# A change to a kernel

A Trainium2 kernel in raw Bass. Each change is traced through the code before it is run; then its result is given, and at the end why.

## The inputs

From the reference program:

~~~python
D_MODEL = 1024
BATCH = 1
SEQ = 512
DEPTH = 1
CHUNK = 64
HEAD_DIM = 64
D_A = 384
HEADS_A = D_A // HEAD_DIM
D_B = 256
HEADS_B = D_B // HEAD_DIM
D_C = 384
HEADS_C = D_C // HEAD_DIM
D_MIX = D_A + D_B + D_C
IN_COLS = 2 * D_A + 3 * D_B + 2 * D_C
CONV_A_WIDTH = 31
CONV_B_WIDTH = 3
SG_BLOCK = 128
PEER_HEADS = 8
D_KEY = 256
N_KEYS = 128
N_EXPERTS = N_KEYS * N_KEYS
TOPK = 16
PEER_BLOCK = 128
PLE_DIM = 256
EPS = 1e-6
D_MIX_2 = D_MODEL
SB_HEADS = 8
SB_HEAD_DIM = 64
SB_WIDTH = SB_HEADS * SB_HEAD_DIM
POOL_WINDOWS = (2, 4, 8, 16)
POOL_GROUPS = len(POOL_WINDOWS)
POOL_WIDTH = D_MIX_2 - SB_WIDTH
POOL_GROUP_DIM = POOL_WIDTH // POOL_GROUPS
IN_PROJ_COLS = 3 * SB_WIDTH + POOL_WIDTH
Q_BLOCK = 128
N_MEM = 256
MEM_HEADS = 4
MEM_HEAD_DIM = D_MODEL // MEM_HEADS
N_EXPERTS_2 = 32
TOP_K = 4
D_FF = D_MODEL
SWIGLU_LIMIT = 7.0
SWIGLU_ALPHA = 1.702
MOE_BLOCK = 128
RMS_EPS = 1e-5
_drawn_inputs = setup_inputs
def setup_inputs(seed=0):
    out = dict(first_inputs(seed))
    for name, value in second_inputs(seed + 1).items():
        if name != "x":
            out[name + "_2"] = value
    return out
def setup_inputs(seed=0):
    import zlib
    import numpy as np
    out = dict(_drawn_inputs(seed))
    spreads = {}
    factors = {'ln_c_b': 2.682,
     'g_mem_q_2': 2.695,
     'b_expert_in_2': 8.0,
     'b_expert_out_2': 8.0,
     'ln_a_b': 2.706,
     'g_ple': 2.695,
     'g_ffn': 3.083}
    for name, (base, spread) in spreads.items():
        noise = np.random.default_rng([zlib.crc32(name.encode()), seed]).standard_normal(out[name].shape)
        drawn = base * np.exp(spread * noise) if base else spread * noise
        out[name] = jnp.asarray(drawn.astype(out[name].dtype))
    for name, factor in factors.items():
        out[name] = (out[name] * factor).astype(out[name].dtype)
    return out
~~~

## The kernel

This version passes the check below. Parts that the changes do not touch are left out, as marked.

~~~python
from contextlib import ExitStack
from itertools import chain
import numpy as np
import concourse.bass as bass
from concourse import mybir
ALU = mybir.AluOpType
ACT = mybir.ActivationFunctionType
F32 = mybir.dt.float32
BF16 = mybir.dt.bfloat16
F16 = mybir.dt.float16
I32 = mybir.dt.int32
U32 = mybir.dt.uint32
AX = mybir.AxisListType.X
P = 128
S = 512
D = 1024
NT = S // P
KD = D // P
NC = 512
D_A, D_B, D_C = 384, 256, 384
TA, TB, TC = D_A // P, D_B // P, D_C // P
# ... lines 22 to 25 left out
PH = 8
NK = 128
TOPK = 16
# ... lines 29 to 40 left out
CHUNK = 4096
# ... lines 42 to 97 left out
def build(nc, t, out):
    ctx = ExitStack()
    with ctx:
        def sb(name, shape, dt=F32):
            return ctx.enter_context(nc.sbuf_tensor(name, shape, dt))
        def sem(name):
            return ctx.enter_context(nc.semaphore(name))
        arena = sb("arena", [P, 9 * CHUNK])
        wring = [arena[:, i * CHUNK:(i + 1) * CHUNK] for i in range(4)]
        tok = arena[:, 4 * CHUNK:5 * CHUNK].rearrange("p (t d) -> p t d", t=NT)
# ... lines 108 to 115 left out
        bank = ctx.enter_context(nc.psum_tensor("banks", [P, 8, NC], F32))
        def const(name, lo=0, hi=None):
            o, w = _C[name]
            return cst[:, o + lo:o + (w if hi is None else hi)]
        def param(name, lo=0, hi=None):
# ... lines 121 to 123 left out
        xn_dram = nc.dram_tensor("ffn_rows", (S, D), F32).ap()
        moe_dram = nc.dram_tensor("moe_rows", (S, D), F32).ap()
        y_dram = nc.dram_tensor("expert_rows", (OVER_AT + NBO * 64, D), F32).ap()
# ... lines 127 to 137 left out
        def steps(eng, labels):
            s = Steps(at[eng], labels)
            at[eng] = s.end()
            return s
        def cols(w, lo, n=NC, k=KD):
# ... lines 143 to 149 left out
        nth = [place[0:i + 1].count(place[i]) for i in range(len(chunks))]
# ... lines 151 to 158 left out
        def over(x, n, p=P):
            return x.rearrange("p (g o) -> p g o", o=1).to_broadcast([p, x.shape[1], n])
# ... lines 161 to 214 left out
        def region(lo, n):
            return X[:, lo:lo + n]
# ... lines 217 to 236 left out
        VAL, GATE, BG, CG, XB, U = 0, TA, 2 * TA, 2 * TA + TB, 2 * TA + 2 * TB, 2 * TA + 3 * TB
# ... lines 238 to 325 left out
        rows = region(0, NT * D).rearrange("p (t d) -> p t d", t=NT)
# ... lines 327 to 453 left out
        def mixer_tensor(eng):
# ... lines 455 to 468 left out
            def mix(i):
                for tt in range(NT):
                    for half in range(2):
                        hd = 2 * i + half
# ... lines 473 to 492 left out
            for c in range(TA):
                nc.tensor.matmul(bank[:, 4 + c, 0:S - P], const("bones"), zT[:, GATE + c, OTHERS], start=True, stop=True).then_inc(pe_done, 1)
        def mixer_gpsimd(eng):
# ... lines 496 to 504 left out
            dst = [zT[:, CG:CG + TB, :], zT[:, XB:XB + TB, :], yb_t]
            for k in range(WB):
                for c in range(TB):
                    w = param("conv_b_w", c * WB + k, c * WB + k + 1)
                    eng.tensor_scalar(dst[k][:, c, :], yb_in[:, c, k:k + S], w, None, ALU.mult).then_inc(pool_done, 1)
            for k in range(1, WB):
                for c in range(TB):
# ... lines 512 to 514 left out
                    eng.tensor_tensor(dst[0][:, c, :], dst[0][:, c, :], dst[k][:, c, :], ALU.add).then_inc(pool_done, 1)
            for c in range(TB):
                eng.wait_ge(pool_done, mixer_po["s", WB - 1, c])
                eng.tensor_tensor(mixT[:, TA + c, :], dst[0][:, c, :], zT[:, BG + c, :], ALU.mult).then_inc(pool_done, 1)
# ... lines 519 to 524 stand in the diff
        Q_PAIRS = [(1, 0, 1), (3, 1, 1), (5, 2, 1), (7, 3, 1), (9, 4, 1), (11, 5, 1), (13, 8, 0), (14, 9, 0), (15, 6, 1), (17, 7, 1),
                   (19, 10, 0), (20, 11, 0), (21, 8, 1), (23, 9, 1), (25, 12, 0), (26, 13, 0), (27, 10, 1), (29, 14, 0), (30, 15, 0),
# ... lines 527 to 529 left out
        def ends_block(c):
            return max(i for i, (g, _, _) in enumerate(STEPS_Q) if g // 4 == c) + 1
# ... lines 532 to 537 left out
        ki = region(o + 32, 2 * TOPK).bitcast(U32).rearrange("p (two k) -> p two k", two=2)
        kf = region(o + 64, 2 * TOPK).rearrange("p (two k) -> p two k", two=2)
        cv = region(o + 96, TOPK)
        ci = region(o + 112, TOPK).bitcast(U32)
        cq = region(o + 128, 2 * TOPK).bitcast(U32)
        cf = region(o + 160, 2 * TOPK)
# ... lines 544 to 551 stand in the diff
        iota16 = const("iota", 0, TOPK).rearrange("p (o i) -> p o i", o=1).to_broadcast([P, 2 * TOPK, TOPK])
# ... lines 553 to 566 stand in the diff
                return nc.vector.max(v[:, 0:8], src)
            if i == 1:
                return nc.vector.max_index(ix[:, 0:8], v[:, 0:8], src)
            if i == 2:
                return nc.vector.match_replace(src, v[:, 0:8], src, LOWEST)
            if i == 3:
# ... lines 573 to 584 stand in the diff
        at["top"] = 0
        TOP = {}
# ... lines 587 to 599 stand in the diff
        def steps_by(n):
# ... lines 601 to 614 stand in the diff
        gelu_done = sem("gelu_done")
        acts_done = sem("acts_done")
        diag_done = sem("diag_done")
        row_added = sem("row_added")
        h_added = sem("h_added")
# ... lines 620 to 633 left out
        sum_bank = [0, 2, 0, 0]
# ... lines 635 to 637 left out
        for i, (pair, _, rest) in enumerate(Q_PAIRS):
# ... lines 639 to 659 left out
        def split_biases(eng):
# ... lines 661 to 667 left out
            eng.wait_ge(pool_done, po["mid"])
            eng.tensor_tensor(B, B, bh, ALU.subtract).then_inc(pool_done, 1)
# ... lines 670 to 685 stand in the diff
        W = 2 * P
        MU = KD * W
        TILES = [(0, 1), (2,), (3,)]
        PASSES = len(TILES)
# ... lines 690 to 711 left out
        for j, unit in enumerate(unit_order):
# ... lines 713 to 727 left out
        WS = [len(x) * P for x in TILES]
# ... lines 729 to 747 left out
        WIDTH = [[W, P], [P, P, P], [P, P, P, P]]
# ... lines 749 to 895 left out
        mid_pe, mid_act, mid_dve, mid_pool = sem("mid_pe"), sem("mid_act"), sem("mid_dve"), sem("mid_pool")
# ... lines 897 to 940 left out
        class Aside:
            def __init__(self, work):
                self.work = work
                self.due = next(work, None)
            def upto(self, pair):
                while self.due is not None and self.due <= pair:
                    self.due = next(self.work, None)
            def rest(self):
                while self.due is not None:
                    self.due = next(self.work, None)
# ... lines 951 to 957 left out
        def due_of(name, s):
            return T[late_pass(s) if name in ("o2", "n3", "mq", "ma") else s].get(name, 256)
        def unit_due(name, s, u, j=1):
# ... lines 961 to 967 stand in the diff
        pT_in = sem("pT_in")
        wpool_in = sem("wpool_in")
        moe_rows_out = sem("moe_rows_out")
        searched = {}
# ... lines 972 to 977 stand in the diff
            return [x[:, i, :] for i in tiles_of(s)]
        def mid_square(eng, name, s, src, junk, ready, eps_col):
            c, n = norm_col(name, s), len(TILES[s])
            yield due_of(name, s)
            for i in range(n):
                for w in ready[i]:
                    eng.wait_ge(*w)
                nc.scalar.activation(junk[i], src[i], ACT.Square, accum_out=stat[:, c + i:c + i + 1])\
                  .then_inc(mid_act, did("act", (name + "q", s, i)))
            eng.wait_ge(*when("act", (name + "q", s, n - 1)))
            nc.scalar.activation(stat[:, c + n:c + 2 * n], stat[:, c:c + n], ACT.Sqrt, scale=1.0 / D, bias=const("eps", eps_col, eps_col + 1))\
              .then_inc(mid_act, did("act", (name + "d", s)))
# ... lines 990 to 1027 left out
        def product(eng, name, s, u, src, by_token, ready):
            use, unit = (name, s, u), (name, late_pass(s) if name in ("o2", "mq", "mo") else s, u)
            b = None
            width = W if by_token else WS[s]
            for j in range(len(TILES[s]) if by_token else 2):
                if j == 0 or len(TILES[s]) > 1:
                    yield unit_due(name, s, u, j)
                if j == 0:
                    for w in ready:
                        eng.wait_ge(*w)
                    eng.wait_ge(unit_in[unit_at[unit][0]], unit_at[unit][1])
                    b = begin(eng, use)
                w = unit_view(unit)
                for k in range(KD):
                    dst = bank[:, b, j * width:(j + 1) * width]
# ... lines 1043 to 1054 left out
        def mid_sp(sp):
# ... lines 1056 to 1059 left out
            def token_side(s):
                lo = TILES[s][0] * P
                sp.dma_start(pT[s], t["p_T"].rearrange("(k p) s -> p k s", p=P)[:, :, lo:lo + WS[s]]).then_inc(pT_in, 16)
            def store_rows(s):
                for i, tt in enumerate(TILES[s]):
                    sp.wait_ge(*when("dve", ("n4s", s, i)))
                    sp.dma_start(moe_dram[tt * P:(tt + 1) * P, :], rows2[s][:, i, :]).then_inc(moe_rows_out, 16)
            gains(t["g_final"].rearrange("(o d) -> o d", o=1))
# ... lines 1068 to 1073 stand in the diff
                    sp.wait_ge(*when("pe", read_last(unit_before[unit])))
                else:
                    sp.wait_ge(row_added, NT * GK)
                    sp.wait_ge(dot_done, NT * GK)
# ... lines 1078 to 1088 stand in the diff
                if unit == ("pg", s, 1) and s:
                    sp.wait_ge(*when("pe", ("pool", s - 1, 3)))
                    token_side(s)
                if unit == ("in2", LAST, 7):
# ... lines 1093 to 1117 left out
        def mid_gpsimd(eng, s):
# ... lines 1119 to 1122 left out
            if s == 0:
                eng.wait_ge(top, all_searched)
# ... lines 1125 to 1131 left out
            for g, win in enumerate(WINS):
                src = uT[s][:, g, :]
                step_ = 1
                for i in range(g + 1):
                    steps_ += 1
                    yield due + steps_ // 2
                    dst = pl[s][i % 2]
                    lo = 2 * step_ - 1
# ... lines 1140 to 1143 left out
                    src = dst
# ... lines 1145 to 1147 left out
                dst = pooled[s][:, g, :]
# ... lines 1149 to 1168 left out
        def kv_act(eng):
            junk = region(8192, 2 * D)
            yield from mid_square(eng, "nm", 0, mem_row, [of_k(junk[:, i * D:(i + 1) * D], 4) for i in range(2)],
                                  [[(mem_in, 16 * TM), (s_done, N_Q)], []], 1)
            for u in range(8):
                yield unit_due("kv", 0, u) + 1
                eng.wait_ge(*when("pe", ("kv", 0, u)))
                dst = kmT[:, 2 * u:2 * u + 2, :] if u < 4 else vm[:, :, (u - 4) * W:(u - 3) * W]
# ... lines 1177 to 1187 left out
        def early_pe(eng, s):
# ... lines 1189 to 1215 left out
            def sums_of(g):
# ... lines 1217 to 1219 left out
                for at_ in range(2):
                    for i in range(n):
                        for j in range(i, n):
                            dst = bank_part(s, b, at_, i)[:, WIDTH[s][i] - WIDTH[s][j]:]
# ... lines 1224 to 1226 left out
            def result_of(g):
# ... lines 1228 to 1230 left out
                for i in range(n):
                    for at_, hd in enumerate((2 * g, 2 * g + 1)):
                        r = hd % 2 * HD
                        lo = WS[s] - WIDTH[s][i]
# ... lines 1235 to 1284 left out
            for ks in (range(4, KD), range(4)):
# ... lines 1286 to 1288 left out
                for u in range(4):
                    unit = ("o2", s, u)
# ... lines 1291 to 1298 left out
        def scores_pe(eng, s):
            for j in range(2 * len(TILES[s])):
# ... lines 1301 to 1305 left out
                for e in range(2):
                    hd = 2 * hh + e
# ... lines 1308 to 1311 left out
        def turned_prob_pe(eng, s):
            for hd in range(MH):
# ... lines 1314 to 1317 left out
                for mt in range(TM):
                    for i in tiles_of(s):
                        lo = mt * WS[s] + i * P
# ... lines 1321 to 1362 left out
                yield from product(eng, "mo", s, u, xT_[s], True, ready)
            yield from mid_turn(eng, "n4", s, row_part(rows2[s]))
# ... lines 1365 to 1371 stand in the diff
                    eng.wait_ge(dot_done, 2 * GK)
                eng.wait_ge(*when("pe", ("pg", s, u)))
                nc.scalar.activation(gates2[s][:, :, u * W:(u + 1) * W], by_rows(("pg", s, u)), ACT.Tanh, scale=0.5)\
                  .then_inc(mid_act, did("act", ("pg", s, u)))
            yield from mid_square(eng, "f", s, hs, junk, [[when("dve", ("ha", s, i))] for i in tiles_of(s)], 0)
            yield from mid_square(eng, "n2", s, hs, junk, [[when("dve", ("fs", s, i))] for i in tiles_of(s)], 1)
            for u in range(8):
                yield unit_due("in2", s, u) + 1
                if u == 0 and s == 0:
                    eng.wait_ge(top, searched[2])
# ... lines 1382 to 1385 left out
                dst = (q2[s][:, 2 * u:2 * u + 2, :] if u < 2 else Ks[s][:, 2 * u - 4:2 * u - 2, :] if u < 4
# ... lines 1387 to 1389 left out
            def softplus(g):
# ... lines 1391 to 1398 left out
                nc.scalar.activation(x, x, ACT.Ln, bias=const("ones", 0, 1)).then_inc(mid_act, did("act", ("ln", s, g)))
# ... lines 1400 to 1458 left out
        def copies_act(eng, kind, s):
            for k in (1, 3):
                yield due_of("ma", s) + (5 if kind == "pt" else 7) + k // 2
                eng.wait_ge(*when("pe", (kind, s, k)))
                dst = (nT if kind == "pt" else xT_)[s][:, 2 * k:2 * k + 2, :]
# ... lines 1464 to 1487 left out
        def add_unit(eng, s, use):
            eng.wait_ge(*when("pe", use))
            hv = h[:, TILES[s][0]:TILES[s][-1] + 1, use[2] * W:(use[2] + 1) * W]
            nc.vector.tensor_tensor(hv, hv, by_rows(use), ALU.add).then_inc(mid_dve, did("dve", use))
        def early_dve(eng, s):
            hs, rows_ = rows_of_h(s), each_row(rows1[s], s)
            yield from mid_scale(eng, "n1", s, hs, rows_, False)
            yield from mid_turned(eng, "n1", s, param("g_ple"), nT[s])
            for i in tiles_of(s):
                yield due_of("e", s) + 1
                for n in range(2):
                    eng.wait_ge(*when("pe", ("e", s, i, n)))
                    if i == 0 and n == 0:
                        eng.wait_ge(*when("act", ("pg", s, 3)))
# ... lines 1502 to 1526 left out
                nc.vector.tensor_tensor(diagonals(s, x), diagonals(s, x), below(s), ALU.mult).then_inc(mid_dve, did("dve", ("mk", s, g)))
# ... lines 1528 to 1533 stand in the diff
                eng.wait_ge(*when("dve", ("t1", s, g)))
# ... lines 1535 to 1555 left out
            if s == 0:
                eng.wait_ge(top, all_searched)
# ... lines 1558 to 1605 left out
        def copies_dve(eng, kind, s):
            for k in (0, 2):
                yield due_of("ma", s) + (5 if kind == "pt" else 7) + k // 2
                eng.wait_ge(*when("pe", (kind, s, k)))
                dst = (nT if kind == "pt" else xT_)[s][:, 2 * k:2 * k + 2, :]
# ... lines 1611 to 1650 left out
        with nc.Block() as block:
            @block.sync
            def _(sp):
                mixer_sync(sp)
                sp.wait_ge(dve_done, projection.dv["scale", NT - 1])
                sp.dma_start(xn_dram[P:S, :].rearrange("(t p) d -> p t d", p=P), rows[:, 1:NT, :]).then_inc(rows_out, 16)
                for c in range(2):
# ... lines 1658 to 1665 stand in the diff
                mixer_gpsimd(eng)
                between = Aside(chain(mid_gpsimd(eng, 0), mid_gpsimd(eng, 1)))
# ... lines 1668 to 1675 stand in the diff
                            eng.wait_ge(pe_done, projection.pe["p", 3, 0])
                        elif place_of[n] in (2, 3, 5):
                            eng.wait_ge(pe_done, projection.pe["p", 3, 1])
                        elif place_of[n] in (6, 7):
                            eng.wait_ge(q_done, ends_block(2))
                        elif place_of[n] == 8:
                            eng.wait_ge(top, searched[0])
# ... lines 1683 to 1691 left out
            def _(eng):
                def find(tt, hd):
                    at_ = TOP["head", tt, hd]
                    for j in range(NBEST):
                        for i in range(2):
                            g = 2 * hd + i
                            src = scores[:, row_of(tt), g, :]
                            if j:
                                eng.wait_ge(top, at_["half", i, j - 1])
                            else:
                                eng.wait_ge(s_copied, scored_by(tt, g))
                            best_step(j, src, kv[:, i, :], ki[:, i, :]).then_inc(top, 1)
                            yield
                    eng.wait_ge(top, at_["half", 1, NBEST - 1])
                    nc.vector.tensor_copy(kf, ki).then_inc(top, 1)
                    yield
                    nc.vector.tensor_tensor(c2, kv[:, 0, :].rearrange("p (i o) -> p i o", o=1).to_broadcast([P, TOPK, TOPK]),
                                            kv[:, 1, :].rearrange("p (o j) -> p o j", o=1).to_broadcast([P, TOPK, TOPK]), ALU.add)\
                      .then_inc(top, 1)
                    yield
                    for j in range(NBEST):
                        eng.wait_ge(top, at_["best", j - 1] if j else at_["cand"])
# ... lines 1714 to 1721 stand in the diff
                    yield
                    nc.vector.tensor_scalar(cq[:, TOPK:2 * TOPK], ci, 15, None, ALU.bitwise_and).then_inc(top, 1)
                    yield
                    eng.wait_ge(top, at_["and"])
                    nc.vector.tensor_copy(cf, cq).then_inc(top, 1)
                    yield
                    eng.wait_ge(top, at_["cf"])
                    nc.vector.tensor_tensor(hot3, over(cf, TOPK), iota16, ALU.is_equal).then_inc(top, 1)
                    yield
                    eng.wait_ge(top, at_["hot"])
                    nc.vector.tensor_tensor(hot4, hot4, kf.rearrange("p two (o i) -> p two o i", o=1)
                                            .to_broadcast([P, 2, TOPK, TOPK]), ALU.mult).then_inc(top, 1)
                    yield
                    eng.wait_ge(top, at_["pick"])
# ... lines 1736 to 1741 stand in the diff
                        g, lo = q // 2, q % 2
                        src = slice(g * HALF, (g + 1) * HALF)
                        nc.vector.scalar_tensor_tensor(out=spread[lo * HALF:(lo + 1) * HALF, :, g], in0=ef[src, lo * 8:lo * 8 + 8],
                                                       scalar=float(NK), in1=ef[src, TOPK + lo * 8:TOPK + lo * 8 + 8],
                                                       op0=ALU.mult, op1=ALU.add).then_inc(top, 1)
                        yield
                def weigh(tt, h0, h1):
                    at_ = TOP["gates", tt, h0, h1]
                    eng.wait_ge(exps, batches.index(("gates", tt, h0, h1)) + 1)
                    nc.vector.tensor_reduce(sm[:, h0:h1], ce[:, h0:h1, :], AX, ALU.add).then_inc(top, 1)
                    yield
                    eng.wait_ge(top, at_["sum"])
# ... lines 1754 to 1759 stand in the diff
                        src = slice(g * HALF, (g + 1) * HALF)
                        nc.vector.tensor_tensor(spread[lo * HALF:(lo + 1) * HALF, :, :, g], ce[src, h0:h1, lo * 8:lo * 8 + 8],
                                                over(sm[src, PH + h0:PH + h1], 8, HALF), ALU.mult).then_inc(top, 1)
                        yield
                def search(items):
                    for item in items:
                        if item[0] == "head":
                            yield from find(item[1], item[2])
                        else:
                            yield from weigh(item[1], item[2], item[3])
# ... lines 1770 to 1779 stand in the diff
                projection.add(eng, 0, 1)
                projection.scale(eng, 0)
# ... lines 1782 to 1796 left out
                    pass
                projection.out(eng, 3)
# ... lines 1799 to 1810 stand in the diff
                        if tt and k == (2 if sum_bank[tt] == sum_bank[tt - 1] else 6):
                            add_tile(tt - 1)
                        if n % PAIR:
                            between.upto(n // PAIR)
# ... lines 1815 to 1818 left out
            def _(eng):
                def exponentials(item):
                    _, tt, h0, h1 = item
                    eng.wait_ge(top, TOP["head", tt, h1 - 1]["sub"])
                    part = ce[:, h0:h1, :].rearrange("p h k -> p (h k)")
                    nc.scalar.activation(part, part, ACT.Exp).then_inc(exps, 1)
                def copy_q(i):
                    g, t0, t1 = STEPS_Q[i]
                    eng.wait_ge(q_done, i + 1)
                    nc.scalar.activation(qT[i % 2][:, t0 * P:t1 * P], bank[:, 4 + i % 2, t0 * P:t1 * P], ACT.Copy).then_inc(q_copied, 1)
                def copy_s(i):
# ... lines 1830 to 1834 left out
                    nc.scalar.activation(scores[:, rows_, g, :], bank[:, 6 + i % 2, :].rearrange("p (t k) -> p t k", t=NT)[:, rows_, :],
                                         ACT.Copy).then_inc(s_copied, 1)
# ... lines 1837 to 1855 left out
                def aside(pair):
                    for what, i in q_pairs.get(pair, []):
# ... lines 1858 to 1860 left out
                            copy_s(i)
                exp_at = {}
# ... lines 1863 to 1881 stand in the diff
                                             scale=gates[:, n + i:n + i + 1]).then_inc(acts_done, 1)
                    for i in range(PAIR):
# ... lines 1884 to 1894 stand in the diff
                between.rest()
                Aside(last_act(eng)).rest()
            @block.tensor
            def _(eng):
# ... lines 1899 to 1960 left out
                between = Aside(chain(kv_pe(eng), early_pe(eng, 0), early_pe(eng, 1), together_pe(eng)))
                for pair in range(NT * GK // PAIR):
# ... lines 1963 to 1975 stand in the diff
                    between.upto(pair)
                between.rest()
                Aside(last_pe(eng)).rest()
# ... lines 1979 to 2018 left out
        def small(lo, n, dt=F32, rows_=P):
# ... lines 2020 to 2028 left out
        hot = sb("hot", [3 * NE, NE], BF16)
# ... lines 2030 to 2040 left out
        GB, UB, YB, HB, XB = (0, 2), (1, 3), (4, 3), (5, 0), 6
# ... lines 2042 to 2103 left out
        with nc.Block() as block:
            @block.sync
            def _(sp):
                for s, p in enumerate(ORDER):
# ... lines 2108 to 2113 left out
                    for c in range(6):
# ... lines 2115 to 2126 left out
                        src = ew[c, :, :] if s == 0 else ew[bass.ds(e6 + c, 1), :, :].rearrange("o p n -> p (o n)")
# ... lines 2128 to 2160 left out
            def _(eng):
# ... lines 2162 to 2182 left out
                def tiles(nrows):
                    width = D * nrows // P
# ... lines 2185 to 2191 left out
                def transpose_act(i, q):
                    for j in range(2):
                        lo = (2 * q + j) * P
                        mm = nc.tensor.transpose(bank[:, HB[q], lo:lo + P], act_[i][:, lo:lo + P], ident)
                    mm.then_inc(h_t[i], 1)
                def into(b_, r0, nrows, c, w):
                    for k in range(4):
                        for tile, lo, width in tiles(nrows):
                            mm = nc.tensor.matmul(bank[tile, b_, 0:width], xT[:, c % 2 * 4 + k, r0:r0 + nrows],
                                                  w[:, k * D + lo:k * D + lo + width], start=c % 2 == 0 and k == 0, stop=False,
                                                  skip_group_check=True)
                    return mm
                def out_of(i, nrows, c, w, ks=range(4)):
                    nj = 8 * nrows // P
                    hv = hT[i].rearrange("p (j m) -> p j m", j=4)
# ... lines 2207 to 2220 left out
                for s, p in enumerate(ORDER):
                    w = [slot(placed(s, c)) for c in range(6)]
                    one_hot = hot[:, p:p + 1].to_broadcast([3 * NE, 64])
                    nth = [s + 1, seconds[s] + 1]
# ... lines 2225 to 2382 left out
                    V(nc.vector.tensor_tensor(oh[:, i, :, :], over(tf[:, i, 0:EK], NE), over_t(const("iota", 0, NE)), ALU.is_equal))
# ... lines 2384 to 2421 left out
                V(nc.vector.tensor_tensor(rowhot, line(const("iota"), NPAIR, P), over(rowa, P), ALU.is_equal))
                V(nc.vector.tensor_tensor(poshot, line(const("iota", 0, NE), NPAIR, NE), over(psel, NE), ALU.is_equal))
                eng.wait_ge(dve_done, dv["poseq"])
                ph4 = poshot.rearrange("p (t k) b -> p t (k b)", t=NT)
                V(nc.vector.tensor_tensor(ph4, ph4, over(const("tok"), EK * NE), ALU.mult))
                V(nc.vector.tensor_tensor(grid, line(pos, NE, NE), over(const("iota", 0, NE), NE), ALU.is_equal))
# ... lines 2428 to 2430 left out
                V(nc.vector.tensor_tensor(grid, grid, line(const("iota", 0, NE), NE, NE), ALU.mult))
# ... lines 2432 to 2435 left out
                V(nc.vector.tensor_scalar(hot[:, :], posf[0:3 * NE, :], cst[0:3 * NE, _C["emod"][0]:_C["emod"][0] + 1], None,
                                          ALU.is_equal))
# ... lines 2438 to 2442 left out
                V(nc.vector.tensor_tensor(oge, over(spare, MAXO), line(const("iota", 0, MAXO), NE, MAXO), ALU.is_gt))
# ... lines 2444 to 2459 left out
                V(nc.vector.tensor_tensor(qge, over(r64, MAXO - 1), line(const("iota", 1, MAXO), NPAIR, MAXO - 1), ALU.is_ge))
# ... lines 2461 to 2466 left out
                V(nc.vector.tensor_tensor(rowhot2, line(const("iota", 0, 64), NPAIR, 64), over(r2, 64), ALU.is_equal))
                eng.wait_ge(dve_done, dv["blk2s"])
                V(nc.vector.tensor_tensor(blkhot2, line(const("iota", 0, NBO), NPAIR, NBO), over(b2sel, NBO), ALU.is_equal))
                eng.wait_ge(dve_done, dv["blkeq"])
                bh4 = blkhot2.rearrange("p (t k) b -> p t (k b)", t=NT)
                V(nc.vector.tensor_tensor(bh4, bh4, over(const("tok"), EK * NBO), ALU.mult))
# ... lines 2473 to 2482 left out
                V(nc.vector.tensor_tensor(grid, line(bend2, NBO, NE), over(const("iota", 0, NBO), NE), ALU.is_le))
# ... lines 2484 to 2531 left out
                    nc.vector.tensor_scalar(hot2[:, :], cst[0:3 * NE, _C["emod"][0]:_C["emod"][0] + 64],
                                            blk2f[0:3 * NE, bass.ds(b, 1)], None, ALU.is_equal).then_inc(hot2_ready, 1)
# ... lines 2534 to 2639 left out
~~~

## The check

Each version is built for the chip and then run in the instruction-level simulator with its race detector on. The run must end, and the outputs must be finite and agree with the reference within bounds. A version can fail by a data race, a semaphore race, a deadlock, NaN or inf, wrong values, a read of memory that it has not written, or a refusal by the build. The simulator fills memory that was never written with NaN and refuses most reads of bytes that still belong to an earlier tile.

## Change 1, to the kernel above

~~~diff
--- before.py
+++ after.py
@@ -519,6 +519,8 @@
         GK = PH * TOPK
         PAIR = 2
         HALF = P // 2
+        BLOCK = P // 4
+        HT = GK // 2
         scores = region(0, NT * HH * NK).rearrange("p (t g k) -> p t g k", t=NT, g=HH)
         qT = [region(10240 + i * S, S) for i in range(2)]
         AHEAD = HH // 2
@@ -544,8 +546,10 @@
         ef = region(o + 192, 2 * TOPK)
         sm = region(o + 224, 2 * PH)
         ce = region(o + 256, PH * TOPK).rearrange("p (h k) -> p h k", h=PH)
-        cand = region(o + 512, TOPK * TOPK)
-        hot = region(o + 768, 2 * TOPK * TOPK)
+        hot = region(o + 512, 2 * TOPK * TOPK)
+        spare3 = sb("spare3", [P, 3 * D // 2])
+        cand = spare3[:, 992:992 + TOPK * TOPK]
+        which = spare3[:, 1248:1248 + TOPK]
         c2 = cand.rearrange("p (i j) -> p i j", i=TOPK)
         hot3 = hot.rearrange("p (c i) -> p c i", i=TOPK)
         hot4 = hot.rearrange("p (two c i) -> p two c i", two=2, i=TOPK)
@@ -553,14 +557,16 @@
         picked = sb("picked", [P, 2 * NT * GK])
         gates = picked[:, 0:NT * GK]
         eidx = picked[:, NT * GK:2 * NT * GK].bitcast(I32)
-        spare3 = sb("spare3", [P, 3 * D // 2])
         ident2 = spare3[:, 0:HALF]
+        ident4 = spare3[:, 960:960 + BLOCK]
         dots = spare3[:, 64:64 + GK]
         gelus = spare3[:, 192:192 + GK]
         acts = spare3[:, 320:320 + GK]
         NDIAG = 8
         diag = spare3[:, 448:448 + NDIAG * HALF].rearrange("p (b m) -> p b m", b=NDIAG)
-        twice = [tok.rearrange("p t d -> p (t d)")[:, i * 2 * D:(i + 1) * 2 * D].rearrange("p (g d) -> p g d", g=2) for i in range(2)]
+        tok_rows = tok.rearrange("p t d -> p (t d)")
+        repeated = [x.rearrange("p (g d) -> p g d", g=2) for x in (tok_rows[:, 0:2 * D], tok_rows[:, 2 * D:4 * D], region(12288, 2 * D))]
+        rows_at = [0, 0, 1, 2, 0, 1, 1, 1]
         NBEST = 5
         def best_step(i, src, v, ix):
             if i == 0:
@@ -573,12 +579,13 @@
                 return nc.vector.max(v[:, 8:16], src)
             return nc.vector.max_index(ix[:, 8:16], v[:, 8:16], src)
         HEAD = [("half", i, j) for j in range(NBEST) for i in range(2)] + ["kf", "cand"] + [("best", j) for j in range(NBEST)]
-        HEAD += ["sub", "shr", "and", "cf", "hot", "pick", "ef"] + [("idx", q) for q in range(4)]
-        GATES = ["sum", "rec"] + [("gate", q) for q in range(4)]
+        HEAD += ["sub", "shr", "and", "cf", "hot", "pick", "ef"]
+        HEAD = [HEAD + [("idx", q) for q in range(4)]] + [HEAD + [("idx", 3)]] * (NT - 1)
+        GATES = [["sum", "rec"] + [("gate", q) for q in range(4)]] + [["sum", "rec", ("gate", 3)]] * (NT - 1)
         START = [("head", 0, 0), ("gates", 0, 0, 1)]
         REST = []
         for tt in range(NT):
-            batches_of = [((0, 1), (1, 2), (2, 3), (3, 4), (4, 5), (5, 6), (6, 8)), ((0, 2), (2, 4), (4, 8)), ((0, 4), (4, 8)), ((0, 4), (4, 8))][tt]
+            batches_of = [((0, 1), (1, 2), (2, 3), (3, 4), (4, 5), (5, 6), (6, 8)), ((0, 2), (2, 4), (4, 6), (6, 8)), ((0, 4), (4, 8)), ((0, 4), (4, 8))][tt]
             for h0, h1 in batches_of[1 if tt == 0 else 0:]:
                 REST += [("head", tt, hd) for hd in range(h0, h1)] + [("gates", tt, h0, h1)]
         FIRST_EVERY, HEAD_EVERY = 12, 10
@@ -587,13 +594,13 @@
         gate_step = {}
         batches = []
         for item in START + REST:
-            TOP[item] = steps("top", HEAD if item[0] == "head" else GATES)
+            TOP[item] = steps("top", (HEAD if item[0] == "head" else GATES)[item[1]])
             if item[0] == "gates":
                 batches.append(item)
                 for hd in range(item[2], item[3]):
                     gate_step[item[1], hd] = TOP[item]["gate", 3]
         def length(item):
-            return len(HEAD if item[0] == "head" else GATES)
+            return len((HEAD if item[0] == "head" else GATES)[item[1]])
         ALL_STEPS = sum(length(item) for item in REST)
         FIRST_STEPS = sum(length(item) for item in REST if item[1] == 0)
         FIRST_DOTS, OTHER_DOTS = FIRST_EVERY * (PH - 1), HEAD_EVERY * (NT - 1) * PH
@@ -601,14 +608,22 @@
             if n < FIRST_DOTS:
                 return -(-FIRST_STEPS * n // FIRST_DOTS)
             return min(ALL_STEPS, FIRST_STEPS - (FIRST_STEPS - ALL_STEPS) * (n - FIRST_DOTS) // OTHER_DOTS)
+        last_of, seen = {}, 0
+        for item in REST:
+            seen += length(item)
+            last_of[item] = next(n for n in range(NT * GK) if steps_by(n + 1) >= seen) // PAIR
+        weighed = [item for item in batches if item[1]]
+        gates_by = {(item[1], hd): 16 * (i + 1) for i, item in enumerate(weighed) for hd in range(item[2], item[3])}
         top = sem("top_steps")
+        index_spread = sem("index_spread")
+        gates_spread = sem("gates_spread")
         exps = sem("top_exp")
         q_done = sem("q_done")
         q_copied = sem("q_copied")
         s_done = sem("s_done")
         s_copied = sem("s_copied")
         rows_out = sem("peer_rows_out")
-        rows_once = [sem(f"rows_once{i}") for i in range(2)]
+        rows_once = [sem(f"rows_once{i}") for i in range(3)]
         rows_twice = sem("rows_twice")
         ident2_ok = sem("ident2_ok")
         dot_done = sem("dot_done")
@@ -670,16 +685,24 @@
             eng.wait_ge(pool_done, po["r2"])
             eng.tensor_copy(b3[2 * NE:3 * NE, :], B[2 * NE:3 * NE, :]).then_inc(pool_done, 1)
             eng.tensor_copy(b3[NE:2 * NE, :], bh[NE:2 * NE, :]).then_inc(pool_done, 1)
-        def load_once(sp, tt):
-            for g in range(2):
-                sp.dma_start(twice[tt % 2][0:HALF, g, :], xn_dram[tt * P + g * HALF:tt * P + (g + 1) * HALF, :])\
-                  .then_inc(rows_once[tt % 2], 16)
+        COPIED = (2, 3, 4, 5)
+        COPY_AT = {56: 2, 60: 3, 120: 4, 154: 5}
+        loaded_by = {ht: 16 * sum(1 if x in COPIED else 4 for x in range(2, ht + 1) if rows_at[x] == rows_at[ht]) for ht in range(2, 2 * NT)}
+        def load_rows(sp, ht):
+            src = xn_dram[ht * HALF:(ht + 1) * HALF, :].rearrange("(g p) d -> p g d", g=2)
+            for j in range(1 if ht in COPIED else 4):
+                sp.dma_start(repeated[rows_at[ht]][j * BLOCK:(j + 1) * BLOCK, :, :], src).then_inc(rows_once[rows_at[ht]], 16)
         def copy_first_rows(g, lo):
-            nc.scalar.activation(twice[0][lo * HALF:(lo + 1) * HALF, g, :], rows[g * HALF:(g + 1) * HALF, 0, :], ACT.Copy)\
+            nc.scalar.activation(repeated[0][lo * HALF:(lo + 1) * HALF, g, :], rows[g * HALF:(g + 1) * HALF, 0, :], ACT.Copy)\
               .then_inc(rows_twice, 1)
-        def copy_twice(eng, tt):
-            eng.wait_ge(rows_once[tt % 2], 32 * ((tt + 1) // 2))
-            nc.scalar.activation(twice[tt % 2][HALF:P, :, :], twice[tt % 2][0:HALF, :, :], ACT.Copy).then_inc(rows_twice, 1)
+        def copy_rows_on(eng, ht, part):
+            x = repeated[rows_at[ht]]
+            n = (1 + part) * BLOCK
+            if part == 0:
+                eng.wait_ge(rows_once[rows_at[ht]], loaded_by[ht])
+            else:
+                eng.wait_ge(rows_twice, 4 + 2 * COPIED.index(ht) + 1)
+            nc.scalar.activation(x[n:2 * n, :, :], x[0:n, :, :], ACT.Copy).then_inc(rows_twice, 1)
         row_at = at["row"]
         at["row"] += 32
         SCALE = (D // MH) ** -0.5
@@ -961,7 +984,7 @@
             if name == "kv":
                 return T_KV + (5 * u + 3 * j) // 2
             if name in ("o2", "mq"):
-                return due_of(name, s) + 2 * u + (s if s else j // 2)
+                return due_of(name, s) + (15 * u + 5 * (2 if s else j)) // 6
             return due_of(name, s) + int(PACE[s] * (u + j / 2))
         unit_rows = t["mid_w"]
         mem_in = sem("mem_in")
@@ -972,6 +995,8 @@
         for tt in range(NT):
             searched[tt] = TOP["head", tt, PH - 1]["half", 1, NBEST - 1]
         all_searched = at["top"]
+        def added_by(tt):
+            return 1 + 3 * tt
         def rows_of_h(s):
             return [h[:, tt, :] for tt in TILES[s]]
         def each_row(x, s):
@@ -1068,6 +1093,10 @@
             token_side(0)
             for j, unit in enumerate(unit_order):
                 name, s, u = unit
+                if unit in (("pg", 1, 2), ("o2", 1, 2)):
+                    ht = 6 if name == "pg" else 7
+                    sp.wait_ge(dot_done, ht * HT)
+                    load_rows(sp, ht)
                 if j < 2:
                     sp.wait_ge(q_done, N_Q)
                 elif unit_before[unit] is not None:
@@ -1078,11 +1107,11 @@
                 sp.dma_start(unit_words(unit), unit_rows[unit_row[name, u], :, :]).then_inc(unit_in[unit_at[unit][0]], 16)
                 if unit == ("kv", 0, 3):
                     sp.wait_ge(dot_done, GK)
-                    load_once(sp, 2)
+                    load_rows(sp, 4)
                 if unit == ("in2", 0, 1):
                     sp.wait_ge(*when("dve", ("ha", 0, 1)))
-                    sp.wait_ge(dot_done, 2 * GK)
-                    load_once(sp, 3)
+                    sp.wait_ge(dot_done, 3 * HT)
+                    load_rows(sp, 5)
                 if unit == ("in2", s, 3):
                     sp.wait_ge(*when("pe", ("e", s, len(TILES[s]) - 1, 1)))
                     sp.dma_start(wpool, t["w_pool_2"][0].rearrange("g c e -> c g e")).then_inc(wpool_in, 16)
@@ -1365,7 +1394,7 @@
         def early_act(eng, s):
             hs, junk = rows_of_h(s), each_row(rows1[s], s)
             free_rows = [(top, searched[1])] if s == 0 else []
-            yield from mid_square(eng, "n1", s, hs, junk, [[(h_added, TILES[s][-1] + 1)] + free_rows] + [[]], 0)
+            yield from mid_square(eng, "n1", s, hs, junk, [[(h_added, added_by(TILES[s][-1]))] + free_rows] + [[]], 0)
             for u in range(4):
                 yield unit_due("pg", s, u) + 1
                 if u == 0 and s == 0:
@@ -1528,6 +1557,8 @@
             def exponents(g):
                 x, z, a = wt[s][g % len(wt[s])], zs[s][g % len(zs[s])], sp_[s][g % len(sp_[s])]
                 eng.wait_ge(*when("dve", ("mk", s, g)))
+                if s == 0 and g == 0:
+                    eng.wait_ge(gates_spread, 16 * len(weighed))
                 if g >= len(wt[s]):
                     eng.wait_ge(*when("pe", ("o", s, g - len(wt[s]))))
                 nc.vector.tensor_tensor(x, z, a, ALU.subtract).then_inc(mid_dve, did("dve", ("t1", s, g)))
@@ -1658,8 +1689,9 @@
                     sp.wait_ge(q_done, ends_block(c))
                     load_chunk(sp, C_Q + 2 + c)
                 sp.wait_ge(rows_out, 16)
+                load_rows(sp, 3)
                 sp.wait_ge(row_added, second_use + 1)
-                load_once(sp, 1)
+                load_rows(sp, 2)
                 mid_sp(sp)
             @block.gpsimd
             def _(eng):
@@ -1668,8 +1700,10 @@
                 for tt in range(NT):
                     for k in range(GK):
                         n = tt * GK + k
-                        if k % TOPK == 0:
+                        if tt == 0 and k % TOPK == 0:
                             eng.wait_ge(top, TOP["head", tt, k // TOPK]["idx", 3])
+                        if tt and k < HT and k % 8 == 0:
+                            eng.wait_ge(index_spread, 16 * ((tt - 1) * PH + k // 8 + 1))
                         if freed_by[n] is not None:
                             eng.wait_ge(row_added, freed_by[n] + 1)
                         elif place_of[n] in (0, 1):
@@ -1714,8 +1748,10 @@
                         best_step(j, cand, cv, ci).then_inc(top, 1)
                         yield
                     eng.wait_ge(top, at_["best", NBEST - 1])
-                    if tt and hd == 0:
-                        eng.wait_ge(top, gate_step[tt - 1, PH - 1])
+                    if tt == 1 and hd == 0:
+                        eng.wait_ge(top, gate_step[0, PH - 1])
+                    if tt > 1 and hd == 0:
+                        eng.wait_ge(gates_spread, 16 * sum(item[1] < tt for item in weighed))
                     nc.vector.tensor_tensor(ce[:, hd, :], cv, cv[:, 0:1].to_broadcast([P, TOPK]), ALU.subtract).then_inc(top, 1)
                     yield
                     nc.vector.tensor_scalar(cq[:, 0:TOPK], ci, 4, None, ALU.logical_shift_right).then_inc(top, 1)
@@ -1736,6 +1772,14 @@
                     nc.vector.tensor_reduce(ef, hot3, AX, ALU.add).then_inc(top, 1)
                     yield
                     eng.wait_ge(top, at_["ef"])
+                    if tt:
+                        nth = (tt - 1) * PH + hd
+                        if nth:
+                            eng.wait_ge(index_spread, 16 * nth)
+                        nc.vector.scalar_tensor_tensor(out=which, in0=ef[:, 0:TOPK], scalar=float(NK), in1=ef[:, TOPK:2 * TOPK],
+                                                       op0=ALU.mult, op1=ALU.add).then_inc(top, 1)
+                        yield
+                        return
                     base = tt * GK + hd * TOPK
                     spread = eidx[:, base:base + TOPK].rearrange("p (i g) -> p i g", g=2)
                     for q in range(4):
@@ -1754,6 +1798,11 @@
                     nc.vector.reciprocal(sm[:, PH + h0:PH + h1], sm[:, h0:h1]).then_inc(top, 1)
                     yield
                     eng.wait_ge(top, at_["rec"])
+                    if tt:
+                        part = ce[:, h0:h1, :]
+                        nc.vector.tensor_tensor(part, part, over(sm[:, PH + h0:PH + h1], TOPK), ALU.mult).then_inc(top, 1)
+                        yield
+                        return
                     spread = gates[:, tt * GK + h0 * TOPK:tt * GK + h1 * TOPK].rearrange("p (h i g) -> p h i g", i=8, g=2)
                     for q in range(4):
                         g, lo = q // 2, q % 2
@@ -1770,10 +1819,17 @@
                 def add_tile(tt):
                     eng.wait_ge(row_added, (tt + 1) * GK)
                     b = sum_bank[tt]
-                    nc.vector.tensor_tensor(h[:, tt, :], h[:, tt, :], bank[:, b:b + 2, :].rearrange("p b n -> p (b n)"),
-                                            ALU.add).then_inc(h_added, 1)
+                    if tt == 0:
+                        nc.vector.tensor_tensor(h[:, tt, :], h[:, tt, :], bank[:, b:b + 2, :].rearrange("p b n -> p (b n)"),
+                                                ALU.add).then_inc(h_added, 1)
+                    else:
+                        nc.vector.tensor_tensor(h[:, tt, 0:NC], h[:, tt, 0:NC], bank[:, b, :], ALU.add).then_inc(h_added, 1)
+                        for lo in (0, HALF):
+                            hv = h[lo:lo + HALF, tt, NC:D]
+                            nc.vector.tensor_tensor(hv, hv, bank[HALF - lo:P - lo, b + 1, :], ALU.add).then_inc(h_added, 1)
                 mixer_vector(eng)
                 nc.vector.tensor_tensor(ident2, ident[:, 0:HALF], ident[:, HALF:P], ALU.add).then_inc(ident2_ok, 1)
+                nc.vector.tensor_tensor(ident4, const("iota", 0, BLOCK), const("emod", 0, BLOCK), ALU.is_equal).then_inc(ident2_ok, 1)
                 opening = search(START)
                 eng.wait_ge(row_in, projection.row_at)
                 projection.add(eng, 0, 0)
@@ -1799,12 +1855,19 @@
                 ahead = search(REST)
                 between = Aside(chain(kv_dve(eng), early_dve(eng, 0), early_dve(eng, 1), together_dve(eng)))
                 for tt in range(NT):
-                    eng.wait_ge(rows_twice, tt + 4)
                     for k in range(GK):
                         n = tt * GK + k
+                        ht = n // HT
+                        if n % HT == 0:
+                            if ht == 0:
+                                eng.wait_ge(rows_twice, 4)
+                            elif ht in COPIED:
+                                eng.wait_ge(rows_twice, 4 + 2 * (COPIED.index(ht) + 1))
+                            elif ht > 1:
+                                eng.wait_ge(rows_once[rows_at[ht]], loaded_by[ht])
                         eng.wait_ge(row_in_slot[place_of[n]], landing[n])
                         u = places[place_of[n]][:, 0:D]
-                        nc.vector.scalar_tensor_tensor(out=u, in0=u, scalar=1.0, in1=twice[tt % 2][:, n % 2, :], op0=ALU.mult,
+                        nc.vector.scalar_tensor_tensor(out=u, in0=u, scalar=1.0, in1=repeated[rows_at[ht]][:, n % 2, :], op0=ALU.mult,
                                                        op1=ALU.mult, accum_out=dots[:, k:k + 1]).then_inc(dot_done, 1)
                         for _ in range(steps_by(n + 1) - steps_by(n)):
                             next(ahead, None)
@@ -1863,19 +1926,45 @@
                 seen = 0
                 for item in REST:
                     if item[0] == "gates":
-                        last_sub = seen - len(HEAD) + HEAD.index("sub")
+                        last_sub = seen - len(HEAD[item[1]]) + HEAD[item[1]].index("sub")
                         n = next(n for n in range(NT * GK) if steps_by(n + 1) > last_sub)
                         exp_at[n // PAIR] = item
                     seen += length(item)
-                eng.wait_ge(ident2_ok, 1)
+                def spread_out():
+                    heads, nth = 0, 0
+                    for item in REST:
+                        kind, tt, h0 = item[0:3]
+                        if tt == 0:
+                            continue
+                        for two in range(2):
+                            yield last_of[item] + two
+                            if two == 0:
+                                eng.wait_ge(top, TOP[item]["idx" if kind == "head" else "gate", 3])
+                            for block in (2 * two, 2 * two + 1):
+                                src = slice(block * BLOCK, (block + 1) * BLOCK)
+                                at_ = tt * GK + two * HT + 8 * h0
+                                for j in range(4):
+                                    dst = slice(j * BLOCK, (j + 1) * BLOCK)
+                                    if kind == "head":
+                                        nc.scalar.activation(eidx[dst, at_:at_ + 8].rearrange("p (i g) -> p i g", g=2)[:, :, block % 2],
+                                                             which[src, 4 * j:4 * j + 4], ACT.Copy).then_inc(index_spread, 1)
+                                    else:
+                                        h1 = item[3]
+                                        nc.scalar.activation(gates[dst, at_:at_ + 8 * (h1 - h0)]
+                                                             .rearrange("p (h i g) -> p h i g", i=4, g=2)[:, :, :, block % 2],
+                                                             ce[src, h0:h1, 4 * j:4 * j + 4], ACT.Copy).then_inc(gates_spread, 1)
+                eng.wait_ge(ident2_ok, 2)
+                spreading = Aside(spread_out())
                 between = Aside(chain(kv_act(eng), early_act(eng, 0), early_act(eng, 1), together_act(eng)))
                 for pair in range(NT * GK // PAIR):
                     n = PAIR * pair
                     tt, k = n // GK, n % GK
                     eng.wait_ge(dot_done, n + PAIR)
                     nc.scalar.activation(gelus[:, k:k + PAIR], dots[:, k:k + PAIR], ACT.Gelu_apprx_tanh).then_inc(gelu_done, 1)
-                    if k % TOPK == 0:
+                    if tt == 0 and k % TOPK == 0:
                         eng.wait_ge(top, gate_step[tt, k // TOPK])
+                    if tt and k % HT % 8 == 0:
+                        eng.wait_ge(gates_spread, gates_by[tt, k % HT // 8])
                     eng.wait_ge(gelu_done, pair + 1)
                     for i in range(PAIR):
                         nc.scalar.activation(acts[:, k + i:k + i + 1], gelus[:, k + i:k + i + 1], ACT.Copy,
@@ -1884,11 +1973,14 @@
                         eng.wait_ge(acts_done, n + i + 1)
                         if n + i >= NDIAG:
                             eng.wait_ge(row_added, n + i - NDIAG + 1)
-                        nc.scalar.activation(diag[:, (n + i) % NDIAG, :], ident2, ACT.Copy,
+                        width = BLOCK if tt else HALF
+                        nc.scalar.activation(diag[:, (n + i) % NDIAG, 0:width], ident4 if tt else ident2, ACT.Copy,
                                              scale=acts[:, k + i:k + i + 1]).then_inc(diag_done, 1)
                     aside(pair)
-                    if pair % (GK // PAIR) == GK // PAIR - 8 and tt + 1 < NT:
-                        copy_twice(eng, tt + 1)
+                    for part in range(2):
+                        if pair - part in COPY_AT:
+                            copy_rows_on(eng, COPY_AT[pair - part], part)
+                    spreading.upto(pair)
                     if pair in exp_at:
                         exponentials(exp_at[pair])
                     between.upto(pair)
@@ -1963,13 +2055,19 @@
                     n = PAIR * pair
                     tt, k = n // GK, n % GK
                     if k == 0 and sum_bank[tt] in sum_bank[0:tt]:
-                        eng.wait_ge(h_added, 1 + max(x for x in range(tt) if sum_bank[x] == sum_bank[tt]))
+                        eng.wait_ge(h_added, added_by(max(x for x in range(tt) if sum_bank[x] == sum_bank[tt])))
                     eng.wait_ge(diag_done, n + PAIR)
                     for half in range(2):
                         for g in range(PAIR):
-                            mm = nc.tensor.matmul(bank[g * HALF:(g + 1) * HALF, sum_bank[tt] + half, :], diag[:, (n + g) % NDIAG, :],
+                            if tt:
+                                lo, width = (2 * (k // HT) + g + 2 * half) % 4 * BLOCK, BLOCK
+                                first, last = k % HT == 0, k % HT == HT - PAIR
+                            else:
+                                lo, width = g * HALF, HALF
+                                first, last = k == 0, k == GK - PAIR
+                            mm = nc.tensor.matmul(bank[lo:lo + width, sum_bank[tt] + half, :], diag[:, (n + g) % NDIAG, 0:width],
                                                   places[place_of[n + g]][:, D + half * NC:D + (half + 1) * NC],
-                                                  start=k == 0, stop=k == GK - PAIR, skip_group_check=True)
+                                                  start=first, stop=last, skip_group_check=True)
                             if half:
                                 mm.then_inc(row_added, 1)
                     aside(pair)
~~~

### Trace

1. Hunks in order.
 - Constants `BLOCK` = 32 and `HT` = 64.
 - `hot` moves to `o + 512`. `cand`, the new `which` and `ident4` lie in `spare3`. `repeated` gets three buffers, the third at `region(12288, 2 * D)`.
 - `HEAD`, `GATES` become lists per tile; tile 1 has batches (0,2),(2,4),(4,6),(6,8).
 - `last_of`, `weighed`, `gates_by` and the semaphores `index_spread`, `gates_spread` and a third `rows_once` are new.
 - `load_rows`, `copy_rows_on` replace `load_once`, `copy_twice`.
 - `unit_due` for "o2"/"mq"; `added_by`; the loads placed in `mid_sp`; the `exponents` wait.
 - Gather waits; the DVE search tails; `add_tile` in three writes; ACT `spread_out`; PE quarter-wide matmuls.

2. Space in `spare3`, 1536 columns. `diag` is 448 + 8*64 = 960. `ident4` is 960:992, `cand` 992:1248, `which` 1248:1264. All disjoint. `hot` now ends at o+1024, `ce` at o+384. No allocation grows.

3. `ident4` is `const("iota", 0, BLOCK)` equal to `const("emod", 0, BLOCK)`. The later code compares `posf[0:3*NE]` with emod column 0 and takes emod columns 0:64 as a block index operand, so emod is p modulo 32 repeated over columns. Its rows 96 to 127 are set in lines left out. Both inputs start at partition 0. ACT waits `ident2_ok` 2, which needs both in-order DVE writes.

4. Layout for tiles 1 to 3. Column n = tt*128 + two*64 + 8*h + 2*i + g. `spread_out` writes partitions 32j.. from `which[src, 4j:4j+4]` with src = block 2*two+g. So each column holds 32 tokens times experts 4j+i. The row buffer for ht = n//64 has at partition 32j+p, slot g, the token ht*64+32g+p, from `"(g p) d -> p g d", g=2`. They agree. Gates use `(h i g)` with i=4, the same columns. 16 increments per item: 2 halves * 2 blocks * 4 parts.

5. Is an int32 write by ACT from fp32 a problem? Values are whole and under 16384, exact in fp32; source and destination start on multiples of 32. Nothing refuses it.

6. PE output. For half 0, lo = (2*(k//64)+g)*32; for half 1 it is shifted by 64 partitions. k=0: blocks 0,1 in bank b and 2,3 in bank b+1. k=64: 2,3 and 0,1. Each quadrant has one `start` at k%64==0 and 32 accumulations. The Trainium skill says zero regions are per bank and quadrant, so no start clears another sum. `add_tile` reads `bank[HALF - lo:P - lo, b + 1]` into `h[lo:lo+HALF]`, undoing the shift. Its two inputs are one SBUF, one PSUM, so the rule about two SBUF inputs in different quadrants is not met.

7. `h_added` counts 1, 4, 7, 10; `added_by` gives the same. PE before tile 2 waits 1, before tile 3 waits 7. The printed `early_act` wait for pass 0 is 4. Any further use in omitted lines is not visible.

8. Search timing. Head length for tt>0 is 10+2+5+7+1 = 25, gates 3. Tile 1: 8*25+4*3 = 212; tiles 2 and 3: 206 each; total 624 over 240 dots, 2.6 per dot, beginning at dot 84. Head h of tile 1 ends near dot 94+10h; its first column is 128+8h. For h=7: about 165 against 184. Tile 2 ends near 245 against 256, tile 3 at 324 against 384.

9. Does ACT wait for its own later spread? Tile 1 gates (6,8) are spread by pair about 84; needed at dot 176, pair 88. (4,6): done near dot 145, pair 73, needed at pair 80. (2,4): pair 64 against 72. `gates_by` values are 16*(i+1), in batch order. Closed.

10. Could `spreading.upto(pair)` wait for a gates item whose `exponentials` comes later in the same pair? "sub" is step 18 of 25, so the item's last step is 10 steps later. At no more than 3 steps a dot that is at least 3 dots, so at least one pair later. `last_sub` uses the per-tile list correctly. The head item itself waits on "idx", which needs no exponential of its own batch. No cycle.

11. `which` reuse: DVE waits `index_spread` 16*nth before writing. ACT finishes the previous head at `last_of + 1`; the next `which` step is 25 steps, about 5 pairs, later. `ce` reuse: for tt>1 the wait is for all earlier tiles' gates; "sub" is 3 pairs after the last gates step, while ACT needs only one. For tt=1 tile 0's last gate step is still waited. All `weighed` items number 8, so the wait before `exponents` is 128, the final count.

12. Gathers: at tt>0, k=0,8..56, the wait is 16*((tt-1)*8+k//8+1). At k=56, all heads and both halves are written, so k≥64 needs none. For tt=3, k=56: 384, the total of 24 heads.

13. Row buffers. `loaded_by`: ht2 16, ht3 16, ht4 16, ht5 32, ht6 96, ht7 160. The four DMAs of ht6 share a semaphore, but 96 needs the full count of all. ht7 is issued after `dot_done` 448, and DVE passed the 96 wait before that, so counts do not mix.
 - Overwrites: ht4 after dots 128, ht5 after 192, ht6 after 384, ht7 after 448; each is the end of the dots on the previous rows in that buffer.
 - Copies: part 0 fills partitions 32:64, part 1 64:128 after `rows_twice` 4+2*index+1. DVE waits for 6, 8, 10, 12 in order.

14. `repeated[2]` covers 12288 to 14336. The visible users of X include `rows` to 4096, `scores` to 8192, `kv_act` junk 8192:10240 and `qT` 10240:11264. If `o` is 11264, the move of `cand` ends the scratch at exactly 12288, but `o` is omitted. The load waits `rows_out`, after the last projection scale. Its last read is dot 255, and pass 0's row work waits `h_added` 4, later. Other tenants are omitted.

15. Deadlock through the unit loads. ht4's load point and copy at pair 120 are as before. ht5 is copied at pair 154, before its use at pair 160, and its load needs ("ha", 0, 1). Whether that is due before about pair 154 rests on table `T`, omitted. For ht6, `sp` stops at ("pg", 1, 2) for dot 384; pass 1 is tile 2, whose sum finishes only after that dot, so no earlier consumer is held by this. ht7 stands at ("o2", 1, 2), needed at pair 224. Its due also rests on omitted tables.

16. `unit_due` for s=1: u=0..3 give 1,4,6,9 against 1,3,5,7. They stay increasing, and each generator's order is unchanged; only interleaving moves.

17. Weighing: layouts, counts, PSUM regions and buffer reuse close on printed lines. The riskiest new access is the ACT read of `ce` after the search has ended; `eng.wait_ge(gates_spread, 16 * len(weighed))` closes the printed overwrite. What stays open is a stall at pair 154 or 224, or a hidden tenant of region 12288. The forecast is a pass, with a deadlock as the likeliest alternative.

Verdict before the run: it passes the check (chance of passing: 69 in 100).

### Result

The version passed the check.

## Why change 1 passed

A near version failed with a data race:

~~~text
RaceCondition: Single-core race (core 0)
WRITE(arena) without proper synchronization with prior op READ(arena) which is Activation instruction #1487, but this WRITE is only synchronized with Activation instructions through #1473.
Prior Instruction I-8914 : ACT Activation wait:S[top_steps]>=890 out=[dt.float32@picked_set+416:[[1024, 32], [2, 16]]] in=[dt.float32@arena_set+32064:[[36864, 32], [16, 4], [1, 4]], 0, 1, 0] func=ActivationFunctionType.Copy  update:S[gates_spread]++1
[cut]
~~~

From that version to this one:

~~~diff
--- before.py
+++ after.py
@@ -1558,4 +1558,6 @@
                 x, z, a = wt[s][g % len(wt[s])], zs[s][g % len(zs[s])], sp_[s][g % len(sp_[s])]
                 eng.wait_ge(*when("dve", ("mk", s, g)))
+                if s == 0 and g == 0:
+                    eng.wait_ge(gates_spread, 16 * len(weighed))
                 if g >= len(wt[s]):
                     eng.wait_ge(*when("pe", ("o", s, g - len(wt[s]))))
~~~

The easiest place to break is the end of the search. In the starting kernel `weigh` on DVE read `ce` and wrote the gates itself, so `top` reaching `all_searched` covered those reads. Now `weigh` stops after scaling `ce` in place, and ACT copies `ce[src, h0:h1, 4 * j:4 * j + 4]` later, so `top` no longer says that `ce` is free. `eng.wait_ge(gates_spread, 16 * len(weighed))` holds back the first `exponents` write, for `s == 0` and `g == 0`. `weighed` has 4+2+2 = 8 items, so the wait is 128, the final count.

The near version lacks only that wait. Its message names an ACT copy that waits for `top_steps` 890, updates `gates_spread` and writes `picked_set+416`. 416 is 3*128 + 4*8, the first half of tile 3, heads 4 to 7, the last gates item. 890 is all search steps: 266 for tile 0, then 212, 206 and 206. The message cuts off the writer. Likely it is `nc.vector.tensor_tensor(x, z, a, ALU.subtract)`, since the added wait stands just before it; where `wt` lies is left out. The rule that a write must be ordered after an earlier read by another engine comes from the message.

On a chip. No chip run of this version is shown, and a pass in the simulator leaves that open.

The trace in hindsight. The forecast was right. Steps 11 and 17 decided it: step 11 counted the 8 items and 128, and step 17 named the ACT read of `ce` with the wait that the near run shows to be needed.

Step 9 is false in "(2,4): pair 64 against 72": 106 steps are reached at dot 124, so the copies run at pairs 62 and 63. The margin only grows.

Step 14 guessed `o` as 11264. The message's offset 32064, less 320 for `ce` at head 4, fits that if `X` starts at 5 * 4096, which is left out. Steps 14 and 15 left hidden tenants of region 12288 and stalls at pairs 154 and 224 open; the pass settles both for the simulator. Step 3 rests on the left-out contents of `emod`.

To carry over. When a scratch buffer's last reader moves from the engine that counts the search steps to another engine, check that the next writer of those bytes is ordered after the new reader's last read of them (here by a wait on the new reader's semaphore at its full count), not only after the old step count.
